# A change to a kernel

A Trainium2 kernel in Tile. Each change is traced through the code before it is run; then its result is given, and at the end why.

## The inputs

From the reference program:

~~~python
D_MODEL = 1024
BATCH = 1
SEQ = 256
DEPTH = 2
HEAD_DIM = 64
CONV_CH = 512
CONV_K = 3
FOX_HEADS = 8
FOX_WIDTH = FOX_HEADS * HEAD_DIM
EVEN_IN = 3 * CONV_CH + 3 * FOX_WIDTH + FOX_HEADS
Q_BLOCK = 128
NSA_GROUPS = 4
NSA_HPG = 4
NSA_HEADS = NSA_GROUPS * NSA_HPG
NSA_WIDTH = NSA_HEADS * HEAD_DIM
NSA_KV = NSA_GROUPS * HEAD_DIM
CMP_LEN = 32
CMP_STRIDE = 16
SLC_LEN = 64
SLC_TOPN = 16
WINDOW = 512
SLC_QCHUNK = 16
ODD_IN = NSA_WIDTH + 6 * NSA_KV + 3 * NSA_HEADS
REL_BUCKETS = 32
REL_MAX_DIST = 128
PEER_HEADS = 8
PEER_NKEYS = 128
PEER_EXPERTS = PEER_NKEYS * PEER_NKEYS
PEER_QDIM = 128
PEER_TOPK = 16
PEER_CHUNK = 128
N_EVEN = (DEPTH + 1) // 2
N_ODD = DEPTH // 2
EPS = 1e-6
NEG_INF = -1e30
FORCE_SCORE = 1e6
SSD_HEADS = 16
SSD_HEAD_DIM = 64
SSD_WIDTH = SSD_HEADS * SSD_HEAD_DIM
SSD_GROUPS = 4
SSD_STATE = 128
CONV_K_2 = 4
SSD_CHUNK = 128
CONV_DIM = SSD_WIDTH + 2 * SSD_GROUPS * SSD_STATE
ATT_HEADS = 16
ATT_HEAD_DIM = 64
ATT_WIDTH = ATT_HEADS * ATT_HEAD_DIM
def setup_inputs(seed=0):
    out = dict(first_inputs(seed))
    for name, value in second_inputs(seed + 1).items():
        if name != "x":
            out[name + "_2"] = value
    return out
def setup_inputs(seed=0):
    import zlib
    import numpy as np
    out = dict(_drawn_inputs(seed))
    spreads = {}
    factors = {'even_q_g': 7.801,
     'even_k_g': 7.219,
     'odd_b_gate': 8.0,
     'odd_q_g': 8.0,
     'odd_k_g': 8.0,
     'odd_cmp_pos': 3.285,
     'ffn1_norm_2': 4.248,
     'd_skip_2': 110.36,
     'ssd_norm_2': 14.15,
     'q_norm_2': 23.1,
     'k_norm_2': 101.307,
     'ffn2_norm_2': 6.113,
     'conv_b_2': 3.493,
     'dt_bias_2': 2.946,
     'a_log_2': 3.393}
    for name, (base, spread) in spreads.items():
        noise = np.random.default_rng([zlib.crc32(name.encode()), seed]).standard_normal(out[name].shape)
        drawn = base * np.exp(spread * noise) if base else spread * noise
        out[name] = jnp.asarray(drawn.astype(out[name].dtype))
    for name, factor in factors.items():
        out[name] = (out[name] * factor).astype(out[name].dtype)
    return out
~~~

## The kernel

This version passes the check below. Parts that the changes do not touch are left out, as marked.

~~~python
from collections import deque
from contextlib import ExitStack, contextmanager
from itertools import chain, islice
import numpy as np
import concourse.bacc as bacc
import concourse.bass as bass
import concourse.tile as tile
from concourse import mybir
from concourse.bass_utils import run_bass_kernel_spmd
F32 = mybir.dt.float32
F32R = mybir.dt.float32r
BF = mybir.dt.bfloat16
# ... lines 13 to 16 left out
OP = mybir.AluOpType
AX = mybir.AxisListType
PSUM = bass.MemoryType.PSUM
DRAM = bass.MemoryType.DRAM
T = 256
D = 1024
NB = 8
EPS = 1e-6
# ... lines 25 to 30 stand in the diff
                    ("ssd_norm", 16), ("conv_w2", 128), ("conv_b2", 32), ("conv_w", 12), ("d_skip", 16),
                    ("e_q_g", 1), ("e_k_g", 1), ("o_q_g", 1), ("o_k_g", 3), ("q_norm2", 2), ("k_norm2", 2),
                    ("b_f", 1), ("b_gate", 1), ("dt_bias", 2), ("a_log", 2), ("pos", 64)):
        SMALL[name] = (at, n)
        at += n
    return at
N_SMALL = _columns()
CONST = {}
def _consts():
    at = 0
# ... lines 41 to 45 left out
class Net:
    def __init__(self, tc, io, ctx):
        self.tc, self.nc, self.io = tc, tc.nc, io
        self.keep = ctx.enter_context(tc.tile_pool(name="keep", bufs=1, reuse_waits="tile"))
        self.bufs = {}
        self.buffers(ctx, w_raw=2, w_hi=3, w_lo=3)
        self.nrm = ctx.enter_context(tc.tile_pool(name="norm", bufs=1, reuse_waits="tile"))
        self.first = ExitStack()
        self.dram = ctx.enter_context(tc.tile_pool(name="dram", bufs=1, space=DRAM))
        self.tmp = self.first.enter_context(tc.tile_pool(name="tmp", bufs=1, reuse_waits="tile"))
        self.nlo = 0
        self.pattern = "VVP"
        self.side = "right"
# ... lines 59 to 63 left out
        cv = io["cvec"]
# ... lines 65 to 79 left out
        self.ident = self.c("ident")
        self.identr = k.tile([16, 16], F32R, name="identr")
# ... lines 82 to 84 left out
        self.esel = self.c("esel")
        self.gsel = self.c("gsel")
# ... lines 87 to 89 left out
    def s(self, name, i=None, n=1, p=128):
        a, w = SMALL[name]
        if i is None:
            return self.sm[:p, a:a + w]
        return self.sm[:p, a + i:a + i + n]
# ... lines 95 to 97 left out
    def in_order(self, *engines):
        bb = self.nc.cur_bb
        start = len(bb.bb.instructions)
        yield
        assert self.nc.cur_bb is bb
        last = {}
        for i in bb.bb.instructions[start:]:
            if i.engine in engines:
                if i.engine in last:
                    self.tc.add_manual_dep(i, last[i.engine], mybir.DependencyInfo(
                        mybir.DependencyClass.NoSync, mybir.DependencyReason.DATA), reason="in_order")
                last[i.engine] = i.name
# ... lines 110 to 122 left out
    def sub(self, out, a, hi, eng=None):
# ... lines 124 to 128 left out
        if eng == "L":
            self.tc.keep_in_program_order(ins)
    def split(self, src, n=D):
        hi = self.buffer("w_hi", [128, D], F32R)
        lo = self.buffer("w_lo", [128, D], F32R)
# ... lines 134 to 146 stand in the diff
        t = self.nrm.tile([128, 1], F32, name="table")
        self.nc.scalar.activation(t, first[1][0][:, :1].bitcast(F32), AF.Abs_reciprocal_sqrt)
        self.pattern, self.nlo = p, 0
    def stage_units(self, ap):
        u, self.ahead = self.ahead or self.units(ap), None
        return u
    def mm3(self, ps, wh, wl, xh, xl, start, stop):
        mm = self.nc.tensor.matmul
        mm(ps, wh, xh, start=start, stop=False, skip_group_check=True)
        mm(ps, wh, xl, start=False, stop=False, skip_group_check=True)
        mm(ps, wl, xh, start=False, stop=stop, skip_group_check=True)
    def gemm(self, ps, w, m=128, x=None):
        self.gemms([ps], [w], m, x)
    def gemms(self, pss, ws, m=128, x=None):
        xh, xl = x or (self.xh, self.xl)
        for c in range(NB):
            for ps, (hi, lo) in zip(pss, ws):
                self.mm3(ps, hi[:, c * m:(c + 1) * m], lo[:, c * m:(c + 1) * m], xh[:, c], xl[:, c],
                         c == 0, c == NB - 1)
    def gemm_rows(self, pss, units, x=None):
        xh, xl = x or (self.xh, self.xl)
        for u in range(4):
            hi, lo = next(units)
            for cc in range(2):
                c = 2 * u + cc
                sl = slice(cc * 512, cc * 512 + 512)
                for tt in range(2):
                    ts = slice(tt * 128, tt * 128 + 128)
                    self.mm3r(pss[tt], xh[:, c, ts], xl[:, c, ts], hi[:, sl], lo[:, sl], c == 0, c == NB - 1)
    def mm3r(self, ps, xh, xl, wh, wl, start, stop):
        mm = self.nc.tensor.matmul
        mm(ps, xh, wh, start=start, stop=False, skip_group_check=True)
        mm(ps, xh, wl, start=False, stop=False, skip_group_check=True)
        mm(ps, xl, wh, start=False, stop=stop, skip_group_check=True)
    def accum(self, acc, w, yh, yl, first, last):
        hi, lo = w
        for n in range(NB):
            sl = slice(n * 128, n * 128 + 128)
            self.mm3(acc[n // 2][:, n % 2], hi[:, sl], lo[:, sl], yh, yl, first and n % 2 == 0, last)
    def accs(self, pool):
        return [pool.tile([128, 2, T], F32, name=f"acc{k}") for k in range(4)]
    def rstd(self, tmp, ps, shape, n, scale=1.0):
        nc = self.nc
        p = shape[0]
        v = tmp.tile([128] + shape[1:], F32, name=f"rs_v{shape[1]}", bufs=1)[:p]
        r = tmp.tile([128] + shape[1:], F32, name=f"rs_r{shape[1]}", bufs=1)[:p]
        nc.scalar.activation(r, ps, AF.Abs_reciprocal_sqrt, bias=self.eps[:p], scale=1.0 / n)
        nc.vector.tensor_scalar(v, ps, 1.0 / n, EPS, op0=OP.mult, op1=OP.add)
        nc.vector.scalar_tensor_tensor(v, v, -0.5 * scale, r, op0=OP.mult, op1=OP.mult)
        nc.vector.tensor_tensor(v, v, r, op=OP.mult)
        nc.vector.scalar_tensor_tensor(v, v, 1.5 * scale, r, op0=OP.add, op1=OP.mult)
        return v
# ... lines 199 to 201 left out
            self.sum = self.nrm.tile([128, T], F32, name="sum", bufs=2)
# ... lines 203 to 207 left out
                sq = self.nrm.tile([128, T], F32, name="sq", bufs=4) if c else self.sum
# ... lines 209 to 229 left out
        hi, lo = (t[:, :, T:] for t in self.wide)
        b = b[:, :, None].to_broadcast([128, NB, 2])
        self.nc.scalar.activation(hi, b, AF.Copy)
        self.nc.vector.tensor_tensor(lo, b, hi.bitcast(F32), op=OP.subtract)
    def first_units(self, pss, units, ps):
        pss = [p[:, :T + 2] for p in pss]
        self.gemms(pss[:2], [next(units), next(units)], x=self.wide)
        p, self.pattern = self.pattern, "L"
        w = next(units)
        self.pattern = p
# ... lines 240 to 245 left out
        t = self.nrm.tile([128, T], F32, name="sq", bufs=4)
        col = tmp.tile([128, 1], F32, name="col", bufs=2)
# ... lines 248 to 250 left out
    def rms(self, ps):
        self.nc.tensor.matmul(ps, self.ones.to_broadcast([128, 128]), self.sum, start=True, stop=True)
        return self.rstd(self.nrm, ps, [128, T], D)
# ... lines 254 to 256 left out
            t = self.nrm.tile([128, T], F32, name="sq", bufs=4)
# ... lines 258 to 261 left out
    def head_stat(self, tmp, ps, src, b, nb, w, start=None, stop=None):
        sq = self.nrm.tile([128, T], F32, name="sq", bufs=4)
        self.nc.scalar.activation(sq[:, :w], src, AF.Square)
        self.nc.tensor.matmul(ps, self.esel[:, 30 - 2 * b:30 - 2 * b + 2 * nb], sq[:, :w],
                              start=b == 0 if start is None else start, stop=b == nb - 1 if stop is None else stop,
                              skip_group_check=True)
# ... lines 268 to 270 left out
    def rows(self, pool, name, src, cut=lambda t: t, shape=None):
        hi, lo = (cut(pool.tile(shape or list(src.shape), F32R, name=name + n)) for n in ("_hi", "_lo"))
        self.nc.vector.tensor_copy(hi, src)
        self.nc.vector.tensor_tensor(lo, src, hi.bitcast(F32), op=OP.subtract)
        return hi, lo
    def spread(self, ps, sel, hi, lo):
        self.nc.tensor.matmul(ps, sel, hi, start=True, stop=False)
        self.nc.tensor.matmul(ps, sel, lo, start=False, stop=True)
    def spread2(self, ps, hl, at, b):
        hi, lo = (h[:, at] if at is not None else h for h in hl)
        self.spread(ps, self.bsel[:hi.shape[0], b * 128:b * 128 + 128], hi, lo)
# ... lines 282 to 307 left out
    def ada_add(self, u0, n):
        sl = slice(u0, u0 + n)
        a = SMALL["ada_b"][0]
        self.nc.vector.tensor_tensor(self.mods[:, sl], self.mods[:, sl], self.sm[:, a + u0:a + u0 + n], op=OP.add)
    def ada_norm(self, layer, half, c0=0, n=NB):
# ... lines 313 to 323 left out
    def residual(self, acc, scale, pool=None, name=None):
        block = self.enter(pool, name) if self.enter else None
        for n in range(NB):
            sc = scale(n) if callable(scale) else scale
            self.nc.vector.scalar_tensor_tensor(self.x[:, n], acc[n // 2][:, n % 2], sc, self.x[:, n], op0=OP.mult,
# ... lines 329 to 335 stand in the diff
        p = W.tile([128, 384], F32, name="p")
        parts = ((0, slice(0, 128)), (1, slice(128, 384)))
        for t, sl in parts:
            nc.vector.tensor_reduce(nm[:, t:t + 1], ps[:, sl], axis=AX.X, op=OP.max, negate=True)
        for t, sl in parts:
# ... lines 341 to 346 left out
        if mult is not None:
            for t, sl in parts:
                nc.vector.scalar_tensor_tensor(p[:, sl], p[:, sl], 1.0, mult[:, sl], op0=OP.mult, op1=OP.mult,
                                               accum_out=sm[:, t:t + 1])
        nc.vector.reciprocal(sm, sm)
# ... lines 352 to 358 stand in the diff
        nc.scalar.activation(pts, pt[:, :384], AF.Copy)
        yield
        mm, pv = nc.tensor.matmul, pv()
        mm(pv[o:o + 64, :], vrow[0], pts[:, 0:256], start=True, stop=False, skip_group_check=True)
        mm(pv[o:o + 64, 128:256], vrow[1], pts[:, 256:384], start=False, stop=True, skip_group_check=True)
    def parts(self, yh, yl, src):
        self.nc.scalar.activation(yh, src, AF.Copy)
        return self.nc.vector.tensor_tensor(yl, src, yh.bitcast(F32), op=OP.subtract).ins
class Flow:
    def __init__(self, E, units, n=0):
        self.E, self.units, self.ahead = E, units, deque()
        self.split(n)
    def split(self, n=1, pattern="V"):
        self.E.pattern, self.E.nlo = pattern, 0
        self.ahead.extend(islice(self.units, n))
    def __next__(self):
        return self.ahead.popleft()
def even_mixer(E):
    nc, tc, io = E.nc, E.tc, E.io
    mm_ = nc.tensor.matmul
    with ExitStack() as ctx:
        S = ctx.enter_context(tc.tile_pool(name="ev", bufs=1, reuse_waits="tile"))
        W = ctx.enter_context(tc.tile_pool(name="evw", bufs=2, reuse_waits="tile"))
        A = ctx.enter_context(tc.tile_pool(name="ada1", bufs=3, reuse_waits="tile"))
        yh = S.tile([128, NB, T], F32R, name="yh")
        yl = S.tile([128, NB, T], F32R, name="yl")
        qk = S.tile([128, 8, T], F32, name="qk")
        E.load_bsel(S)
        maskb = S.tile([128, 384], BF, name="maskb")
        nc.gpsimd.dma_start(maskb, io["causal"])
        identb = S.tile([128, 128], BF, name="identb")
# ... lines 390 to 407 left out
        flow = Flow(E, chain(E.stage_units(io["even_in"]), E.units(io["even_out"])), 1)
        with tc.tile_pool(name="acc", bufs=1, space=PSUM, reuse_waits="tile") as pool:
# ... lines 410 to 415 left out
                t = E.nrm.tile([128, T], F32, name="sq", bufs=4)
# ... lines 417 to 425 left out
        with ExitStack() as ctx2:
            at = ctx.enter_context(tc.tile_pool(name="at", bufs=2, space=PSUM, reuse_waits="tile"))
            pvp = ctx.enter_context(tc.tile_pool(name="pv", bufs=1, space=PSUM, reuse_waits="tile"))
            E.tp = ctx.enter_context(tc.tile_pool(name="tp", bufs=1, space=PSUM, reuse_waits="tile"))
            mm = ctx2.enter_context(tc.tile_pool(name="mm", bufs=3, space=PSUM, reuse_waits="tile"))
            st = ctx2.enter_context(tc.tile_pool(name="st", bufs=1, space=PSUM, reuse_waits="tile"))
            nc.vector.tensor_copy(identb, E.ident)
            v = S.tile([128, 2, 512], F32, name="v")
            rows = [mm.tile([128, 512], F32, name="mm") for _ in range(2)]
            stat = st.tile([16, 2, T], F32, name="stat")
            gate = mm.tile([128, T], F32, name="mm")
# ... lines 437 to 442 left out
                sq = E.nrm.tile([128, T], F32, name="sq", bufs=4)
                nc.scalar.activation(sq, qk[:, u], AF.Square)
                squares.append((u, sq))
            def stats():
                while squares:
                    u, sq = squares.popleft()
                    mm_(stat[:8, u // 4], E.esel[:, 30 - 2 * (u % 4):38 - 2 * (u % 4)], sq, start=u == 0,
                        stop=u % 4 == 3, skip_group_check=True)
# ... lines 451 to 486 left out
            def spread(blk):
                ps = at.tile([128, 2, T], F32, name="at")
                for k in range(2):
                    E.spread2(ps[:, k], r, k, blk)
                for k in range(2):
                    u = 4 * k + blk
                    nc.vector.scalar_tensor_tensor(qk[:, u], qk[:, u], E.s("e_k_g" if k else "e_q_g", 0), ps[:, k],
                                                   op0=OP.mult, op1=OP.mult)
            pvs = []
            def sums(h):
                if h % 2 == 0:
                    pvs.append(pvp.tile([128, T], F32, name="pv"))
                return pvs[-1]
            def head(h, between):
                blk, o = h // 2, h % 2 * 64
                ps = at.tile([128, 384], F32, name="at")
# ... lines 503 to 528 left out
                ps = mm.tile([128, T], F32, name="mm")
# ... lines 530 to 532 left out
                    cc = W.tile([128, T], F32, name="cc")
# ... lines 534 to 537 left out
                    cv = W.tile([128, T], F32, name="cv")
# ... lines 539 to 548 left out
        with tc.tile_pool(name="acc", bufs=1, space=PSUM, reuse_waits="tile") as ap:
# ... lines 550 to 559 left out
        E.ada_left = ADA[2 * E.ada_at:]
def log1p(E, out, e, t):
    nc = E.nc
    nc.vector.tensor_scalar(t, e, 1.0, None, op0=OP.add)
    nc.scalar.activation(out, t, AF.Ln)
    nc.vector.scalar_tensor_tensor(e, t, 1.0, e, op0=OP.subtract, op1=OP.subtract)
    nc.vector.reciprocal(t, t)
    nc.vector.tensor_tensor(e, e, t, op=OP.mult)
    nc.vector.tensor_tensor(out, out, e, op=OP.subtract)
def ffn(E, i, half):
    nc, tc, io = E.nc, E.tc, E.io
    with ExitStack() as ctx:
        W = ctx.enter_context(tc.tile_pool(name="ffw", bufs=2, reuse_waits="tile"))
        acc = E.accs(ctx.enter_context(tc.tile_pool(name="acc", bufs=1, space=PSUM, side=E.side, reuse_waits="tile")))
        mm = ctx.enter_context(tc.tile_pool(name="mm", bufs=4, space=PSUM, side=E.other(), reuse_waits="tile"))
        units = E.stage_units(io[f"ffn{half}_{i}"])
# ... lines 576 to 591 left out
        for k in range(NF):
            pg = mm.tile([128, T], F32, name="mm")
            pu = mm.tile([128, T], F32, name="mm")
# ... lines 595 to 605 left out
            if k > 1:
                E.gemm(pu, next(units))
                drain(*ready.pop(0))
# ... lines 609 to 612 left out
def peer(E, l):
    nc, tc, io = E.nc, E.tc, E.io
    NJ, TB = 128, 4
    with ExitStack() as ctx:
        K = ctx.enter_context(tc.tile_pool(name="pk", bufs=1, reuse_waits="tile"))
        mm = ctx.enter_context(tc.tile_pool(name="mm", bufs=2, space=PSUM, reuse_waits="tile"))
        g2 = ctx.enter_context(tc.tile_pool(name="g2", bufs=2, space=PSUM, reuse_waits="tile"))
        acc = E.accs(ctx.enter_context(tc.tile_pool(name="acc", bufs=1, space=PSUM, reuse_waits="tile")))
        ring = K.tile([128, NJ, T], F32, name="ring")
        V = ctx.enter_context(tc.tile_pool(name="wv", bufs=3, reuse_waits="tile"))
# ... lines 623 to 625 left out
        E.ups, E.begun, E.weighed, E.summing = 0, 0, 0, False
# ... lines 627 to 629 left out
                    yield mm.tile([128, T], F32, name="mm")
# ... lines 631 to 633 left out
        bank = banks()
        ahead, later, waits, evacs = deque(), deque(), [], []
# ... lines 636 to 649 left out
                t = E.nrm.tile([128, T], F32, name="sq", bufs=4)
# ... lines 651 to 662 left out
        def take(shape, dtype=F32):
# ... lines 664 to 676 left out
        cv = take([2, 8, 16])
# ... lines 678 to 701 left out
        E.pattern = "P"
        E.first_units(firsts, wq, g2.tile([128, T], F32, name="g2"))
# ... lines 704 to 706 left out
            q = E.nrm.tile([128, T], F32, name="sq", bufs=4)
# ... lines 708 to 800 left out
                def turned():
                    vector.tensor_copy(IT, tr[:, 0])
                    vector.tensor_copy(JT, tr[:, 1])
                    vector.tensor_copy(G1, tr2[:, 0])
                    vector.tensor_tensor(G2, tr2[:, 0], G1, op=OP.subtract)
# ... lines 806 to 831 left out
                oj = E.nrm.tile([128, 128, TB], F16, name="sum", bufs=2)
                o1 = V.tile([128, 128, TB], F16, name="wl")
                o2 = E.nrm.tile([128, 128, TB], F16, name="sq", bufs=4)
# ... lines 835 to 844 left out
        pieces, due, pattern, weighing = routing(), 0.0, "P", 0
# ... lines 846 to 873 left out
        E.summing = True
        E.pattern, E.nlo = "VP", 0
# ... lines 876 to 881 left out
        E.pattern = "VP"
# ... lines 883 to 886 left out
    nc, io = E.nc, E.io
    mm_ = nc.tensor.matmul
    with E.tc.tile_pool(name="odb", bufs=1, reuse_waits="tile") as B:
# ... lines 890 to 900 left out
        ps = pool.tile([128, 512], F32, name="tp")
        for k in range(3):
            mm_(ps[:16, :384], tb[:, k], oh[:, :384], start=k == 0, stop=k == 2)
        line = B.tile([16, 384], F32, name="line")
        nc.vector.tensor_copy(line, ps[:16, :384])
        E.lines = E.dram.tile([16, 384], F32, name="lines")
        nc.gpsimd.dma_start(E.lines, line)
        ps = pool.tile([128, 2, 16, 16], F32, name="tp")
# ... lines 909 to 916 left out
        E.biasc = E.dram.tile([128, 512], F32, name="biasc_d")
        nc.gpsimd.dma_start(E.biasc, biasc.rearrange("p t h n -> p (t h n)"))
def odd_mixer(E):
    nc, tc, io = E.nc, E.tc, E.io
    mm_ = nc.tensor.matmul
    with ExitStack() as ctx:
        S = ctx.enter_context(tc.tile_pool(name="od", bufs=1, reuse_waits="tile"))
        W = ctx.enter_context(tc.tile_pool(name="odw", bufs=3, reuse_waits="tile"))
# ... lines 925 to 927 left out
        at = ctx.enter_context(tc.tile_pool(name="at", bufs=2, space=PSUM, reuse_waits="tile"))
        pvp = ctx.enter_context(tc.tile_pool(name="pv", bufs=1, space=PSUM, reuse_waits="tile"))
        tp = ctx.enter_context(tc.tile_pool(name="tp", bufs=1, space=PSUM, reuse_waits="tile"))
# ... lines 931 to 942 left out
        if True:
            mm = ctx3.enter_context(tc.tile_pool(name="mm", bufs=3, space=PSUM, reuse_waits="tile"))
            st = ctx3.enter_context(tc.tile_pool(name="st", bufs=1, space=PSUM, reuse_waits="tile"))
# ... lines 946 to 1060 left out
        def attend(a):
# ... lines 1062 to 1089 left out
            for j in range(4):
                u = a * 4 + j
                pv = pvp.tile([128, T], F32, name="pv")
                for hf in range(2):
# ... lines 1094 to 1119 left out
                    for br in range(2):
                        pt = tp.tile([128, 384], F32, name="tp")
# ... lines 1122 to 1131 left out
                        mm_(pv[o:o + 64, 128:], vr[:, 1, vs], pts[:, 256:], start=False, stop=False,
                            skip_group_check=True)
# ... lines 1134 to 1140 left out
        acc = E.accs(ctx.enter_context(tc.tile_pool(name="acc", bufs=1, space=PSUM, reuse_waits="tile")))
        attend(1)
        E.pattern = "P"
        units = E.units(io["odd_out"])
# ... lines 1145 to 1149 left out
def second_mixer(E, i):
    nc, tc, io = E.nc, E.tc, E.io
    mm_ = nc.tensor.matmul
    at0 = SMALL["mix_norm"][0] + 8 * i
    with ExitStack() as ctx:
        S = ctx.enter_context(tc.tile_pool(name="sx", bufs=1, reuse_waits="tile"))
# ... lines 1156 to 1169 stand in the diff
        nc.scalar.dma_start(masks, io["dilate"])
# ... lines 1171 to 1341 stand in the diff
STAGES = ("ada0", "even", "peer0", "odd", "peer1") + tuple(f"{n}_{i}" for i in range(2) for n in ("ffn1", "mix", "ffn2"))
def build(tc, io, out, stages=STAGES):
    with ExitStack() as ctx:
        E = Net(tc, io, ctx)
        ctx.push(E.first)
# ... lines 1347 to 1353 left out
        for i in range(2):
            for h in (1, 2):
                todo[f"ffn{h}_{i}"] = (f"ffn{h}_{i}", (f"ffn{h}_norm", 8 * i), lambda E, i=i, h=h: ffn(E, i, h))
            todo[f"mix_{i}"] = (f"mix_{i}_in", ("mix_norm", 8 * i), lambda E, i=i: second_mixer(E, i))
# ... lines 1358 to 1364 stand in the diff
                k = ("even", "peer0", "odd", "peer1").index(name)
                E.ab = E.ada_norm(k // 2, k % 2)
                E.shift(E.mods[:, k * 24:k * 24 + 8])
                return E.norm_start(E.ab[0], None)
# ... lines 1369 to 1372 left out
        with tc.tile_pool(name="norm_ps", bufs=1, space=PSUM) as pool:
# ... lines 1374 to 1376 left out
        for name, nxt in zip(names, names[1:] + [None]):
            if name == "odd" and "lines" in stages:
                with tc.tile_pool(name="tp", bufs=1, space=PSUM, reuse_waits="tile") as tp:
# ... lines 1380 to 1512 left out
def kernel(**inputs):
    arrays = layout(inputs)
    nc = bacc.Bacc("TRN2", target_bir_lowering=False, num_devices=1, dynamic_dma_scratch_size=4096)
    io = {n: nc.dram_tensor(n, a.shape, mybir.dt.from_np(a.dtype), kind="ExternalInput").ap() for n, a in arrays.items()}
# ... lines 1517 to 1522 left out
~~~

## The check

Each version is built for the chip and then run in the instruction-level simulator with its race detector on. The run must end, and the outputs must be finite and agree with the reference within bounds. A version can fail by a data race, a semaphore race, a deadlock, NaN or inf, wrong values, a read of memory that it has not written, or a refusal by the build. The simulator fills memory that was never written with NaN and refuses most reads of bytes that still belong to an earlier tile. Tile gives a tile its slot at its first write; tiles of one tag take their slots in the order in which the code first writes them, while other ready work may be reordered; a deadlock over slots is found when the kernel is built.

## Change 1, to the kernel above

~~~diff
--- before.py
+++ after.py
@@ -25,6 +25,7 @@
 NEG = -1e30
 SMALL = {}
 ADA = [b for c in range(8) for b in (8 + c, c)] + list(range(16, 96))
+MIX_IN = list(range(12)) + [12, 13, 20, 14, 15, 21, 16, 17, 22, 18, 19, 23]
 def _columns():
     at = 0
     for name, n in (("ada_b", 96), ("norm_g", 32), ("ffn1_norm", 16), ("mix_norm", 16), ("ffn2_norm", 16),
@@ -134,13 +135,13 @@
         self.nc.scalar.activation(hi[:, :n], src, AF.Copy)
         self.sub(lo[:, :n], src, hi[:, :n].bitcast(F32))
         return hi, lo
-    def units(self, ap):
-        for k in range(ap.shape[0]):
+    def units(self, ap, order=None):
+        for k in order or range(ap.shape[0]):
             t = self.load(ap[k])
             for j in range(2):
                 yield self.split(t[:, j * D:(j + 1) * D])
-    def prefetch(self, ap):
-        u = self.units(ap)
+    def prefetch(self, ap, order=None):
+        u = self.units(ap, order)
         p, self.pattern, self.nlo = self.pattern, "VP", 0
         first = [next(u), next(u)]
         self.ahead = chain(first, u)
@@ -329,7 +330,7 @@
                                                 op1=OP.add)
             if block:
                 block(n)
-    def attend(self, W, ps, mult, vrow, pv, o, between=None):
+    def attend(self, W, ps, mult, vrow, pv, o, between=None, tp=None):
         nc = self.nc
         nm = W.tile([128, 2], F32, name="nm")
         sm = W.tile([128, 2], F32, name="sm")
@@ -352,7 +353,7 @@
         for t, sl in parts:
             nc.scalar.activation(p[:, sl], p[:, sl], AF.Copy, scale=sm[:, t:t + 1])
         yield
-        pt = self.tp.tile([128, 512], F32, name="tp")
+        pt = tp() if tp else self.tp.tile([128, 512], F32, name="tp")
         for k in range(3):
             nc.tensor.transpose(pt[:, k * 128:k * 128 + 128], p[:, k * 128:k * 128 + 128], self.ident)
         pts = W.tile([128, 384], F32, name="pts")
@@ -1156,14 +1157,15 @@
         W = ctx.enter_context(tc.tile_pool(name="sxw", bufs=2, reuse_waits="tile"))
         yh = S.tile([128, 16, T], F32R, name="yh")
         yl = S.tile([128, 16, T], F32R, name="yl")
+        order = ctx.enter_context(ExitStack())
         at = ctx.enter_context(tc.tile_pool(name="at", bufs=2, space=PSUM, side=E.side, reuse_waits="tile"))
         pvp = ctx.enter_context(tc.tile_pool(name="pv", bufs=1, space=PSUM, side=E.side, reuse_waits="tile"))
-        E.tp = tp = ctx.enter_context(tc.tile_pool(name="tp", bufs=1, space=PSUM, side=E.side, reuse_waits="tile"))
+        tp = ctx.enter_context(tc.tile_pool(name="tp", bufs=1, space=PSUM, side=E.side, reuse_waits="tile"))
         ctx2 = ctx.enter_context(ExitStack())
         mm = ctx2.enter_context(tc.tile_pool(name="mm", bufs=3, space=PSUM, side=E.other(), reuse_waits="tile"))
         st = ctx2.enter_context(tc.tile_pool(name="st", bufs=1, space=PSUM, side=E.other(), reuse_waits="tile"))
         scale = lambda c: E.sm[:, at0 + c:at0 + c + 1]
-        units = E.stage_units(io[f"mix_{i}_in"])
+        bank = lambda: mm.tile([128, T], F32, name="mm")
         qk = S.tile([128, 16, T], F32, name="qk")
         tc.keep_in_program_order(E.load_bsel(S))
         masks = S.tile([128, 512], F32, name="masks")
@@ -1171,171 +1173,271 @@
         mult, tri = masks[:, :384], masks[:, 384:]
         maskb = S.tile([128, 384], BF, name="maskb")
         nc.gpsimd.dma_start(maskb, io["dilate_mask"])
+        dw = W.tile([128, 128], F32, name="dw", bufs=1)
+        nc.scalar.dma_start(dw, io[f"mix_{i}_dt"])
         identb = S.tile([128, 128], BF, name="identb")
-        nc.vector.tensor_copy(identb, E.ident)
         v = S.tile([128, 2, D], F32, name="v")
         xn = yh[:, :NB], yl[:, :NB]
+        xs = S.tile([128, 8, T], F32, name="xs")
+        bc = S.tile([128, 8, T], F32, name="bc")
+        z = S.tile([128, 8, T], F32, name="z")
+        cbm = S.tile([128, 4, 384], F32, name="cbm")
+        skip = S.tile([128, 8], F32, name="skip")
+        flow = Flow(E, chain(E.stage_units(io[f"mix_{i}_in"]), E.units(io[f"mix_{i}_out"])), 2)
+        order.enter_context(E.in_order(*(e.engine for e in (nc.tensor, nc.vector, nc.scalar, nc.sync))))
         stat = st.tile([16, 2, T], F32, name="stat")
-        for u in range(0, 16, 2):
-            pss = [mm.tile([128, T], F32, name="mm"),
-                   pvp.tile([128, T], F32, name="pv") if u == 2 else mm.tile([128, T], F32, name="mm")]
-            ws = [next(units) for _ in range(2)]
-            if u == 0:
-                E.gemms(pss, ws)
-                rms = E.rms(tp.tile([128, T], F32, name="tp"))
+        squares = deque()
+        def scaled(u, ps):
+            nc.vector.tensor_tensor(qk[:, u], ps, rms, op=OP.mult)
+            sq = E.nrm.tile([128, T], F32, name="sq", bufs=4)
+            nc.scalar.activation(sq, qk[:, u], AF.Square)
+            squares.append((u, sq))
+        def stats():
+            while squares:
+                u, sq = squares.popleft()
+                mm_(stat[:, u // 8], E.esel[:, 30 - 2 * (u % 8):46 - 2 * (u % 8)], sq, start=u == 0, stop=u % 8 == 7,
+                    skip_group_check=True)
+        def normal(c):
+            t = E.nrm.tile([128, T], F32, name="sum", bufs=2)
+            nc.vector.scalar_tensor_tensor(t, E.x[:, c], scale(c), rms, op0=OP.mult, op1=OP.mult)
+            E.parts(xn[0][:, c], xn[1][:, c], t)
+        first = [bank(), bank(), bank(), pvp.tile([128, T], F32, name="pv")]
+        flow.split()
+        E.gemms(first[:2], [next(flow), next(flow)])
+        flow.split(3)
+        E.gemm(first[2], next(flow))
+        rms = E.rms(tp.tile([128, T], F32, name="tp"))
+        flow.split()
+        E.gemm(first[3], next(flow))
+        flow.split()
+        for u in range(4):
+            scaled(u, first[u])
+        nc.vector.tensor_copy(identb, E.ident)
+        for u in range(4, 16):
+            ps = bank()
+            E.gemm(ps, next(flow))
+            stats()
+            flow.split()
+            scaled(u, ps)
+            if u < 12:
+                normal(u - 4)
+        dt, acum = (S.tile([16, T], F32, name=n) for n in ("dt", "acum"))
+        e, t1, l, one = (t[:, k] for t in (S.tile([16, 2, T], F32, name=n) for n in ("s_hi", "s_lo"))
+                         for k in range(2))
+        zero, ea = (S.tile([16, 1], F32, name=n) for n in ("zero", "ea"))
+        rel = S.tile([16, 128], F32, name="rel")
+        col = S.tile([128, 5, 16], F32, name="col")
+        acums = []
+        def steps():
+            db = E.s("dt_bias", i, p=16)
+            ps = at.tile([128, T], F32, name="at")
+            E.gemm(ps[:16], E.split(dw, 128), 16, xn)
+            nc.vector.memset(one, 1.0)
+            nc.scalar.activation(t1, ps[:16], AF.Abs, bias=db)
+            nc.scalar.activation(e, t1, AF.Exp, scale=-1.0)
+            nc.vector.tensor_scalar(zero, e[:, :1], 0.0, None, op0=OP.mult)
+            nc.scalar.activation(ea, E.s("a_log", i, p=16), AF.Exp, bias=zero)
+            nc.vector.tensor_scalar(dt, ps[:16], db, 0.0, op0=OP.add, op1=OP.max)
+            yield
+            log1p(E, l, e, t1)
+            yield
+            nc.vector.tensor_tensor(dt, dt, l, op=OP.add)
+            nc.vector.tensor_scalar(e, dt, ea, -1.0, op0=OP.mult, op1=OP.mult)
+            for c in range(2):
+                sl = slice(c * 128, c * 128 + 128)
+                nc.vector.tensor_tensor_scan(acum[:, sl], one[:, sl], e[:, sl], 0.0, op0=OP.mult, op1=OP.add)
+            nc.vector.tensor_scalar(rel, acum[:, :128], acum[:, 127:128], None, op0=OP.subtract)
+            acums.extend(E.rows(S, "acum", acum))
+            yield
+            ps = at.tile([128, 5, 16], F32, name="at")
+            for k, src in enumerate((acum[:, :128], rel, acum[:, 128:], dt[:, :128], dt[:, 128:])):
+                nc.tensor.transpose(ps[:, k], src, E.ident[:16, :16])
+            nc.vector.tensor_copy(col, ps)
+        heads, pvs, turns = {}, [], [0]
+        def turned():
+            turns[0] += 1
+            return (tp, st)[turns[0] % 2].tile([128, 512], F32, name=("tp", "stat")[turns[0] % 2])
+        def spread(blk):
+            ps = at.tile([128, 2, T], F32, name="at")
             for k in range(2):
-                if u:
-                    E.gemm(pss[k], ws[k])
-                nc.vector.tensor_tensor(qk[:, u + k], pss[k], rms, op=OP.mult)
-                E.head_stat(W, stat[:, u // 8], qk[:, u + k], (u + k) % 8, 8, T, start=u + k == 0,
-                            stop=(u + k) % 8 == 7)
-            if u == 2:
-                for c in range(NB):
-                    t = E.nrm.tile([128, T], F32, name="sq", bufs=4)
-                    nc.vector.scalar_tensor_tensor(t, E.x[:, c], scale(c), rms, op0=OP.mult, op1=OP.mult)
-                    E.parts(xn[0][:, c], xn[1][:, c], t)
-                dw = W.tile([128, 128], F32, name="dw", bufs=1)
-                nc.scalar.dma_start(dw, io[f"mix_{i}_dt"])
-                ps = at.tile([128, T], F32, name="at")
-                E.gemm(ps[:16], E.split(dw, 128), 16, xn)
-                dt, acum = (S.tile([16, T], F32, name=n) for n in ("dt", "acum"))
-                e, t1, l, one = (t[:, k] for t in (S.tile([16, 2, T], F32, name=n) for n in ("r_hi", "r_lo"))
-                                 for k in range(2))
-                db = E.s("dt_bias", i, p=16)
-                nc.vector.memset(one, 1.0)
-                nc.scalar.activation(t1, ps[:16], AF.Abs, bias=db)
-                nc.scalar.activation(e, t1, AF.Exp, scale=-1.0)
-                zero, ea = (S.tile([16, 1], F32, name=n) for n in ("zero", "ea"))
-                nc.vector.tensor_scalar(zero, e[:, :1], 0.0, None, op0=OP.mult)
-                nc.scalar.activation(ea, E.s("a_log", i, p=16), AF.Exp, bias=zero)
-                nc.vector.tensor_scalar(dt, ps[:16], db, 0.0, op0=OP.add, op1=OP.max)
-                log1p(E, l, e, t1)
-                nc.vector.tensor_tensor(dt, dt, l, op=OP.add)
-                nc.vector.tensor_scalar(e, dt, ea, -1.0, op0=OP.mult, op1=OP.mult)
-                for c in range(2):
-                    sl = slice(c * 128, c * 128 + 128)
-                    nc.vector.tensor_tensor_scan(acum[:, sl], one[:, sl], e[:, sl], 0.0, op0=OP.mult, op1=OP.add)
-                rel = S.tile([16, 128], F32, name="rel")
-                nc.vector.tensor_scalar(rel, acum[:, :128], acum[:, 127:128], None, op0=OP.subtract)
-                ps = at.tile([128, 5, 16], F32, name="at")
-                for k, src in enumerate((acum[:, :128], rel, acum[:, 128:], dt[:, :128], dt[:, 128:])):
-                    nc.tensor.transpose(ps[:, k], src, E.ident[:16, :16])
-                col = S.tile([128, 5, 16], F32, name="col")
-                nc.vector.tensor_copy(col, ps)
-                acum = E.rows(S, "acum", acum)
-        r = E.rstd(W, stat, [16, 2, T], 64)
-        nc.vector.tensor_scalar(r[:, 0], r[:, 0], 0.125, None, op0=OP.mult)
-        r = E.rows(S, "r", r)
+                E.spread2(ps[:, k], r, k, blk)
+            for k in range(2):
+                u = 8 * k + blk
+                nc.vector.scalar_tensor_tensor(qk[:, u], qk[:, u], E.s("k_norm2" if k else "q_norm2", i), ps[:, k],
+                                               op0=OP.mult, op1=OP.mult)
+        def sums(h):
+            if h % 2 == 0:
+                pvs.append(pvp.tile([128, T], F32, name="pv"))
+            return pvs[-1]
+        def head(h, between):
+            blk, o = h // 2, h % 2 * 64
+            ps = at.tile([128, 384], F32, name="at")
+            mm_(ps, identb, maskb, start=True, stop=False, skip_group_check=True)
+            mm_(ps[:, 0:128], qk[o:o + 64, blk, 0:128], qk[o:o + 64, 8 + blk, 0:128], start=False, stop=False,
+                skip_group_check=True)
+            mm_(ps[:, 128:384], qk[o:o + 64, blk, 128:256], qk[o:o + 64, 8 + blk], start=False, stop=True,
+                skip_group_check=True)
+            heads[h] = E.attend(W, ps, mult, [v[:, tt, h * 64:h * 64 + 64] for tt in range(2)], lambda: sums(h), o,
+                                between, turned)
+            next(heads[h])
+        def tick(t):
+            if t < 16:
+                if t % 2 == 0:
+                    spread(t // 2)
+            if 1 <= t < 17:
+                head(t - 1, lambda: t > 1 and next(heads[t - 2], None))
+            elif t == 17:
+                next(heads[15], None)
+            if 3 <= t < 19:
+                next(heads[t - 3], None)
+                if (t - 3) % 2:
+                    blk = (t - 3) // 2
+                    E.parts(yh[:, 8 + blk], yl[:, 8 + blk], pvs[-1])
+        ticks, slots, at_slot = iter(range(19)), 27, [0, 0]
+        def slot():
+            at_slot[0] += 1
+            while at_slot[1] * slots < at_slot[0] * 19 and at_slot[1] < 19:
+                tick(at_slot[1])
+                at_slot[1] += 1
+        pieces = steps()
         for half in range(2):
             pv = [mm.tile([128, 512], F32, name="mm") for _ in range(2)]
-            E.gemm_rows(pv, units, xn)
+            for u in range(4):
+                hi, lo = next(flow)
+                for cc in range(2):
+                    c = 2 * u + cc
+                    sl = slice(cc * 512, cc * 512 + 512)
+                    for tt in range(2):
+                        ts = slice(tt * 128, tt * 128 + 128)
+                        E.mm3r(pv[tt], xn[0][:, c, ts], xn[1][:, c, ts], hi[:, sl], lo[:, sl], c == 0, c == NB - 1)
+                stats()
+                flow.split()
+                if half == 0 and u == 0:
+                    r = E.rstd(W, stat, [16, 2, T], 64)
+                    nc.vector.tensor_scalar(r[:, 0], r[:, 0], 0.125, None, op0=OP.mult)
+                    r = E.rows(S, "r", r)
+                elif half == 0 or u == 0:
+                    next(pieces, None)
+                else:
+                    slot()
             for tt in range(2):
                 nc.scalar.activation(v[:, tt, half * 512:half * 512 + 512], pv[tt], AF.Copy)
-        for blk in range(8):
-            for u in (blk, 8 + blk):
-                ps = at.tile([128, T], F32, name="at")
-                E.spread2(ps, r, u // 8, u % 8)
-                nc.vector.scalar_tensor_tensor(qk[:, u], qk[:, u], E.s("q_norm2" if u < 8 else "k_norm2", i), ps,
-                                               op0=OP.mult, op1=OP.mult)
-            pv = pvp.tile([128, T], F32, name="pv")
-            for hf in range(2):
-                h, o = 2 * blk + hf, 64 * hf
-                ps = at.tile([128, 384], F32, name="at")
-                mm_(ps, identb, maskb, start=True, stop=False, skip_group_check=True)
-                mm_(ps[:, 0:128], qk[o:o + 64, blk, 0:128], qk[o:o + 64, 8 + blk, 0:128], start=False, stop=False,
-                    skip_group_check=True)
-                mm_(ps[:, 128:384], qk[o:o + 64, blk, 128:256], qk[o:o + 64, 8 + blk], start=False, stop=True,
-                    skip_group_check=True)
-                for _ in E.attend(W, ps, mult, [v[:, tt, h * 64:h * 64 + 64] for tt in range(2)], lambda: pv, o):
-                    pass
-            E.parts(yh[:, 8 + blk], yl[:, 8 + blk], pv)
-        xs = S.tile([128, 8, T], F32, name="xs")
-        bc = S.tile([128, 8, T], F32, name="bc")
-        cbm = S.tile([128, 4, 384], F32, name="cbm")
-        skip = S.tile([128, 8], F32, name="skip")
         nc.vector.tensor_scalar(skip, E.s("d_skip", i * 8, 8), 0.5, None, op0=OP.mult)
+        later = deque()
         def silu2(dst, src):
             th = W.tile([128, T], F32, name="th")
             nc.scalar.activation(th, src, AF.Tanh, scale=0.5)
             nc.vector.scalar_tensor_tensor(dst, th, 1.0, src, op0=OP.add, op1=OP.mult)
-        for u in range(16):
-            E.pattern = "VVP" if u < 8 else "V"
-            ps = mm.tile([128, T], F32, name="mm")
-            E.gemm(ps, next(units), x=xn)
-            cv = W.tile([128, T], F32, name="cv")
-            k = i * 64 + u * 4
-            nc.scalar.activation(cv, ps, AF.Identity, bias=E.s("conv_b2", i * 16 + u), scale=E.s("conv_w2", k + 3))
-            for j in (2, 1, 0):
-                d = 3 - j
-                nc.vector.scalar_tensor_tensor(cv[:, d:], ps[:, :T - d], E.s("conv_w2", k + j), cv[:, d:],
-                                               op0=OP.mult, op1=OP.add)
-            silu2(bc[:, u] if u < 8 else xs[:, u - 8], cv)
-            if u == 7:
-                for g in range(4):
-                    ps = tp.tile([128, 384], F32, name="tp")
-                    mm_(ps[:, :256], bc[:, g, :128], bc[:, 4 + g], start=True, stop=False, skip_group_check=True)
-                    mm_(ps[:, 256:], bc[:, g, 128:], bc[:, 4 + g, 128:], start=False, stop=True,
-                        skip_group_check=True)
-                    cv3, ps3 = (t.rearrange("p (a l) -> p a l", a=3) for t in (cbm[:, g], ps))
-                    nc.vector.scalar_tensor_tensor(cv3[:, 0::2], ps3[:, 0::2], 0.25,
-                                                   tri[:, None, :].to_broadcast([128, 2, 128]), op0=OP.mult, op1=OP.mult)
-                    nc.scalar.activation(cv3[:, 1], ps3[:, 1], AF.Copy, scale=0.25)
-                xr = S.tile([128, 2, D], F32, name="bc")
-            elif u >= 8 and u % 4 == 3:
-                for tt in range(2):
-                    ps = tp.tile([128, 512], F32, name="tp")
-                    for k in range(4):
-                        nc.tensor.transpose(ps[:, k * 128:k * 128 + 128], xs[:, u - 11 + k, tt * 128:tt * 128 + 128],
-                                            E.ident)
-                    nc.scalar.activation(xr[:, tt, (u - 11) * 128:(u - 7) * 128], ps, AF.Copy, scale=0.5)
-        z = S.tile([128, 8, T], F32, name="v")
-        E.pattern = "VVP"
-        for u in range(8):
-            ps = mm.tile([128, T], F32, name="mm")
-            E.gemm(ps, next(units), x=xn)
-            silu2(z[:, u], ps)
+        def products(g):
+            ps = turned()[:, :384]
+            mm_(ps[:, :256], bc[:, g, :128], bc[:, 4 + g], start=True, stop=False, skip_group_check=True)
+            mm_(ps[:, 256:], bc[:, g, 128:], bc[:, 4 + g, 128:], start=False, stop=True, skip_group_check=True)
+            cv3, ps3 = (t.rearrange("p (a l) -> p a l", a=3) for t in (cbm[:, g], ps))
+            nc.vector.scalar_tensor_tensor(cv3[:, 0::2], ps3[:, 0::2], 0.25,
+                                           tri[:, None, :].to_broadcast([128, 2, 128]), op0=OP.mult, op1=OP.mult)
+            nc.scalar.activation(cv3[:, 1], ps3[:, 1], AF.Copy, scale=0.25)
+        xr = []
+        def across(u, tt):
+            if not xr:
+                xr.append(S.tile([128, 2, D], F32, name="bc"))
+            ps = turned()
+            for k in range(4):
+                nc.tensor.transpose(ps[:, k * 128:k * 128 + 128], xs[:, u + k, tt * 128:tt * 128 + 128], E.ident)
+            nc.scalar.activation(xr[0][:, tt, u * 128:(u + 4) * 128], ps, AF.Copy, scale=0.5)
+        for p in MIX_IN[12:]:
+            for u in (2 * p - 24, 2 * p - 23):
+                ps = bank()
+                E.gemm(ps, next(flow), x=xn)
+                if later:
+                    later.popleft()()
+                flow.split()
+                if u < 16:
+                    cv = W.tile([128, T], F32, name="cv")
+                    k = i * 64 + u * 4
+                    nc.scalar.activation(cv, ps, AF.Identity, bias=E.s("conv_b2", i * 16 + u),
+                                         scale=E.s("conv_w2", k + 3))
+                    for j in (2, 1, 0):
+                        d = 3 - j
+                        nc.vector.scalar_tensor_tensor(cv[:, d:], ps[:, :T - d], E.s("conv_w2", k + j), cv[:, d:],
+                                                       op0=OP.mult, op1=OP.add)
+                    silu2(bc[:, u] if u < 8 else xs[:, u - 8], cv)
+                    if u == 7:
+                        later.extend(lambda g=g: products(g) for g in range(4))
+                    elif u >= 8 and u % 4 == 3:
+                        later.extend(lambda tt=tt, u=u: across(u - 11, tt) for tt in range(2))
+                else:
+                    silu2(z[:, u - 16], ps)
+                slot()
+        assert at_slot[1] == 19
+        while later:
+            later.popleft()()
         ctx2.close()
         acc = E.accs(ctx.enter_context(tc.tile_pool(name="acc", bufs=1, space=PSUM, side=E.other(), reuse_waits="tile")))
         stat = tp.tile([16, 2, T], F32, name="tp")
-        for blk in range(8):
-            g = blk // 2
+        ms = {}
+        def decay(h):
+            ps = at.tile([128, T], F32, name="at")
+            E.spread(ps, E.identr[:, h:h + 1].to_broadcast([16, 128]), *acums)
+            m = ms[h] = W.tile([128, 384], F32, name="m", bufs=3)
+            for k, sl in enumerate((slice(0, 128), slice(128, 256), slice(128, 256))):
+                nc.scalar.activation(m[:, k * 128:k * 128 + 128], ps[:, sl], AF.Relu, bias=col[:, k, h:h + 1],
+                                     scale=-1.0)
+            nc.scalar.activation(m, m, AF.Exp, scale=-1.0)
+            for k, sl in enumerate((slice(0, 256), slice(256, 384))):
+                nc.vector.scalar_tensor_tensor(m[:, sl], m[:, sl], col[:, 3 + k, h:h + 1], cbm[:, h // 4, sl],
+                                               op0=OP.mult, op1=OP.mult)
+        def states(blk):
             pv = pvp.tile([128, T], F32, name="pv")
             for hf in range(2):
                 h, o = 2 * blk + hf, 64 * hf
-                ps = at.tile([128, T], F32, name="at")
-                E.spread(ps, E.identr[:, h:h + 1].to_broadcast([16, 128]), *acum)
-                m = W.tile([128, 384], F32, name="m")
-                for k, sl in enumerate((slice(0, 128), slice(128, 256), slice(128, 256))):
-                    nc.scalar.activation(m[:, k * 128:k * 128 + 128], ps[:, sl], AF.Relu, bias=col[:, k, h:h + 1],
-                                         scale=-1.0)
-                nc.scalar.activation(m, m, AF.Exp, scale=-1.0)
-                for k, sl in enumerate((slice(0, 256), slice(256, 384))):
-                    nc.vector.scalar_tensor_tensor(m[:, sl], m[:, sl], col[:, 3 + k, h:h + 1], cbm[:, g, sl],
-                                                   op0=OP.mult, op1=OP.mult)
-                hs = slice(h * 64, h * 64 + 64)
-                mm_(pv[o:o + 64], xr[:, 0, hs], m[:, :256], start=True, stop=False, skip_group_check=True)
-                mm_(pv[o:o + 64, 128:], xr[:, 1, hs], m[:, 256:], start=False, stop=True, skip_group_check=True)
+                m, hs = ms.pop(h), slice(h * 64, h * 64 + 64)
+                mm_(pv[o:o + 64], xr[0][:, 0, hs], m[:, :256], start=True, stop=False, skip_group_check=True)
+                mm_(pv[o:o + 64, 128:], xr[0][:, 1, hs], m[:, 256:], start=False, stop=True, skip_group_check=True)
             y = W.tile([128, T], F32, name="y")
             nc.vector.scalar_tensor_tensor(y, xs[:, blk], skip[:, blk:blk + 1], pv, op0=OP.mult, op1=OP.add)
             nc.vector.scalar_tensor_tensor(z[:, blk], y, 0.5, z[:, blk], op0=OP.mult, op1=OP.mult)
             sq = E.nrm.tile([128, T], F32, name="sq", bufs=4)
             nc.scalar.activation(sq, z[:, blk], AF.Square)
-            mm_(stat[:4, 0], E.gsel[:, 3 - g:7 - g], sq, start=blk == 0, stop=blk == 7)
-        E.pattern = "P"
-        units = E.units(io[f"mix_{i}_out"])
-        for k in range(8, 16):
-            E.accum(acc, next(units), yh[:, k], yl[:, k], k == 8, False)
-        r = E.rows(S, "r", E.rstd(E.nrm, stat[:4, 0], [4, T], 256), lambda t: t[:4, 0], [16, 2, T])
+            squares.append((blk, sq))
+        def gated():
+            while squares:
+                blk, sq = squares.popleft()
+                g = blk // 2
+                mm_(stat[:4, 0], E.gsel[:, 3 - g:7 - g], sq, start=blk == 0, stop=blk == 7)
+        def out(k):
+            E.accum(acc, next(flow), yh[:, k], yl[:, k], k == 8, k == 7)
+            flow.split()
+        decay(0)
+        decay(1)
         for blk in range(8):
+            if blk < 6:
+                out(8 + blk)
+            gated()
+            if blk < 7:
+                decay(2 * blk + 2)
+            states(blk)
+            if blk < 7:
+                decay(2 * blk + 3)
+        out(14)
+        gated()
+        r = E.rows(S, "s", E.rstd(E.nrm, stat[:4, 0], [4, T], 256), lambda t: t[:4, 0], [16, 2, T])
+        out(15)
+        def finish(blk):
             g = blk // 2
             if blk % 2 == 0:
-                ps = at.tile([128, T], F32, name="at")
-                E.spread(ps, E.identr[:4, g:g + 1].to_broadcast([4, 128]), *r)
+                spreads.append(at.tile([128, T], F32, name="at"))
+                E.spread(spreads[-1], E.identr[:4, g:g + 1].to_broadcast([4, 128]), *r)
             y = W.tile([128, T], F32, name="y")
-            nc.vector.scalar_tensor_tensor(y, z[:, blk], E.s("ssd_norm", i * 8 + blk), ps, op0=OP.mult, op1=OP.mult)
+            nc.vector.scalar_tensor_tensor(y, z[:, blk], E.s("ssd_norm", i * 8 + blk), spreads[-1], op0=OP.mult,
+                                           op1=OP.mult)
             E.parts(yh[:, blk], yl[:, blk], y)
+        spreads = []
+        finish(0)
         for blk in range(8):
-            E.accum(acc, next(units), yh[:, blk], yl[:, blk], False, blk == 7)
+            if blk < 7:
+                finish(blk + 1)
+            out(blk)
+        order.close()
         E.pattern = "VVP"
         E.residual(acc, 1.0)
         E.side = E.other()
@@ -1358,7 +1460,7 @@
         def enter(name, pool=None, tile=None):
             ap, scale, _ = todo[name]
             if name != "even":
-                E.prefetch(io[ap] if isinstance(ap, str) else ap)
+                E.prefetch(io[ap] if isinstance(ap, str) else ap, MIX_IN if name[:3] == "mix" else None)
             if name == "even":
                 return E.norm_start(None, pool.tile([128, T], F32, name=tile))
             if not scale:
~~~

### Trace

1. Hunks in order.
- `MIX_IN` is a new 24-entry list.
- `units`/`prefetch` take an `order`.
- `attend` takes `tp`, a callable giving the transpose bank.
- The mixer opens an `order` stack and drops `E.tp`; `bank` draws from tag `mm`.
- The body is rewritten around `Flow`, with lookahead over `w_hi`/`w_lo`. `E.in_order` is set on tensor, vector, scalar and sync. `z` gets its own 8 KiB, `s_hi`/`s_lo` are new tags, `m` has 3 slots, and `st` is reused through `turned`.
- `enter` passes `MIX_IN` for mix stages.

2. Does `MIX_IN` match the consumer? Entries 0 to 11 give 24 units: 16 for q/k and 8 for the two v halves (4 each). Then `u in (2 * p - 24, 2 * p - 23)`: p=12 gives 0,1; p=13 gives 2,3; p=20 gives 16,17 (z); p=19 gives 14,15; p=23 gives 22,23. Every block appears once. `mix_out` follows in the chain and is taken as 8..15, then 0..7, as before. The indices agree.

3. Do the generators line up? `steps` has three yields, so four pieces, taken at half 0 u=1,2,3 and half 1 u=0. `slot()` runs at half 1 u=1,2,3 and 24 times later, 27 in all, so `slots` matches. Slot 1 runs tick 0; by the last, which has 27*19, tick 18 has run. Head h is begun at tick h+1, moved at h+2 by `between` (head 15 by a direct `next`), and its PV runs at h+3. Where `between` is called inside `attend` is left out. Tick 3 comes at slot 5 (81 < 95), after both v halves are copied. `acums` and `col` are filled by half 1 u=0, before `decay`.

4. Are reused tags safe? The second `bc` tile (`xr`) is first written in `across`. `later` is FIFO, and all four `products` precede the first `across`, so the reads of the old `bc` come first in code. `s_hi`/`s_lo` hold e, t1, l, one until the scan; `rows(S, "s", ...)` rewrites them much later. `turned` takes `stat` only from the first head on, after `E.rstd(W, stat, ...)` has read it. These close.

5. PSUM: at 2, pv 1, tp 1, mm 3, st 1 is eight banks. `later` is drained before `ctx2.close()`, and `acc` takes the four freed. For `m` with 3 slots: decay(0), (1), (2) fill it, states(0) frees two, decay(3) follows. No cycle there.

6. Weight slots: `self.buffers(ctx, w_raw=2, w_hi=3, w_lo=3)` gives three. Units are named A, B, C and so on. `Flow(..., 2)` holds A, B. `flow.split()` makes A, B, C: three slots full. `E.gemms(first[:2], ...)` consumes A, B. `flow.split(3)` writes D, E, F: D in A's slot, E in B's, F in C's. F waits for the gemm of C, which comes next in code. Is that already a cycle? Gemm C needs only C's split and the third `mm` bank, and the tensor queue has no wait on F. So it proceeds.

7. Continuing: ahead is D, E, F. `E.rms` follows, its matmul on tensor and its arithmetic on scalar and vector behind F. `flow.split()` writes G into D's slot and waits for gemm D. Gemm D goes to the `pv` bank and needs nothing after G, so it runs. Ahead is E, F, G.

8. The next `flow.split()` writes H into E's slot. Gemm E is the one at u=4, since `next(flow)` there pops E. Between them stands `for u in range(4): scaled(u, first[u])`, whose first instruction is `nc.vector.tensor_tensor(qk[:, u], ps, rms, op=OP.mult)`. Can gemm E run before these? Its `ps = bank()` is the fourth `mm` tile, while `first[0]`, `first[1]`, `first[2]` hold the three slots. It must wait until `scaled(0)` has read `first[0]`.

9. Can `scaled(0)` run before H's split? With pattern "V" the low part is taken to be a vector subtract (the body of `sub` is left out; `split` sets `self.E.pattern, self.E.nlo = pattern, 0`). `E.in_order` chains each vector instruction to the one before, so `scaled(0)` stands behind H's subtract. That subtract needs the `w_lo` slot held by E until gemm E. So:
- H's subtract waits for gemm E;
- gemm E waits for an `mm` bank, hence for `scaled(0)`;
- `scaled(0)` waits for H's subtract.
The loop is closed. The priority of other work cannot break it, because the vector order is forced.

10. Could a larger count apply? `buffers` itself and part of `build` are left out, and a later call with more slots is not visible. The printed count is three.

11. A second place with the same excess: through the u loop the lookahead stays at four (pop one, split one). In `steps`, `E.split(dw, 128)` takes a further weight slot while four units are ahead, and its gemm precedes all of theirs on tensor. Five slots would be needed; with three or four it also waits for a gemm queued behind its own.

12. Space: growth is about 8 KiB for `z`, 4 KiB for `s_hi`/`s_lo`, 1.5 KiB for `m`. The total cannot be formed from the printed lines. The PSUM operands keep their engines: matmuls write PSUM, scalar and vector evacuate it, and the Trainium skill's rule against GpSimd in PSUM is not touched.

13. Weighing: indices, generator counts and tag reuse close. The lookahead does not: `flow.split(3)` leaves four units ahead on three slots, and with forced vector order the first q/k evacuation cannot start. This holds on every schedule and is met at slot allocation while building. The forecast is a deadlock; the one reservation is a possible hidden enlargement of `w_hi`/`w_lo`.

Verdict before the run: it deadlocks (chance of passing: 24 in 100).

### Result

The version deadlocked.

~~~text
DeadlockException: Deadlock detected!
Tile w_hi_27854 (needed by I-27856, InstActivation from kernel.py::135) is waiting for a slot of tag 'w_hi' (without tag= or offset=, a tile's tag is its name) of pool 'w_hi1' (bufs=3); all of that tag's slots are held by w_hi_27756, w_hi_27821, w_hi_27849.
Tile w_raw_28096 (needed by I-28097, InstDMACopy from kernel.py::122) is waiting for a slot of tag 'w_raw' (without tag= or offset=, a tile's tag is its name) of pool 'w_raw0' (bufs=2); all of that tag's slots are held by w_raw_27900, w_raw_28001.
If the tiles on a line above must be live at the same time, raise bufs= for their tag or give some of them another tag.
  line 1620, in kernel: with tile.TileContext(nc) as tc:
~~~

## Trying a fix

Step 11 found it: w_hi_27854, split at kernel.py::135, likely belongs to `E.split(dw, 128)`. It lies five numbers past w_hi_27849: one split's four, then the `at` tile. The operand needs slots outside the lookahead; its w_raw_28096 line is likely just backlog.

~~~diff
--- before.py
+++ after.py
@@ -1232,5 +1232,5 @@
             db = E.s("dt_bias", i, p=16)
             ps = at.tile([128, T], F32, name="at")
-            E.gemm(ps[:16], E.split(dw, 128), 16, xn)
+            E.gemm(ps[:16], E.rows(S, "acum", dw), 16, xn)
             nc.vector.memset(one, 1.0)
             nc.scalar.activation(t1, ps[:16], AF.Abs, bias=db)
~~~

The small operand no longer needs a lookahead slot. Its parts take 512 bytes each under `acum_hi` and `acum_lo`, already 1 KiB each, so space does not grow; `acums` is first written after the `dw` product. The remaining lookahead pops one unit and splits one, provided hidden slots cover four units, against step 9. The high part is now rounded on vector. A later fault in the long unrun body is the main risk. Chance of passing: 66 in 100.

The patched version passed the check.

The run confirms that the build ends and the outputs agree once `dw` draws no lookahead slot; it does not show how many slots the left-out lines give, which the forecast guessed. The patched version was not run on a chip. It cures the fault and keeps the lookahead. It gives up the high part's copy on scalar, now on vector. "Needs slots outside the lookahead" is too strong: holding back one `flow.split()` before `steps` could also free a slot.

## Why change 1 failed

A tile that needs a slot cannot wait on a reader that is forced behind its own consumer. The rule comes from the code plus the message: by half 0, u=1, 22 units are split and 18 multiplied, and the reader that would free a slot is the v gemm at u=2, which `E.in_order` holds behind the `dw` gemm on tensor.

In the earlier passing kernel the same call was safe. Units were pulled with `next(units)` at use, and the u=2 pair was already multiplied, so no weight unit was held unread ahead of dw.

On a chip. The build stops while the instructions are being ordered, so no program exists and nothing reaches a chip.

The trace in hindsight. The outcome came by a wrong cause; the real one stands in step 11, as a second place.

Step 9, "The loop is closed", is false: the patched version keeps those lookahead lines and builds. Step 13, "four units ahead on three slots", is false: four are ahead, but they fit. The holder list shows why: 27756 to 27821 spans 65 numbers, about the code of two units with their gemms, so one unit's tile is likely in another pool than 'w_hi1'. The words in step 13 that "the first q/k evacuation cannot start" are false for the same reason. The slot assignments in steps 6 to 8 rest on the same count of three: with a fourth slot, "F in C's" with its wait for the gemm of C, "writes G into D's slot" and "writes H into E's slot" are false, as F would take B's slot, G C's and H D's, each already multiplied. What step 8 says of the `mm` banks holds. The enlargement itself is in left-out lines, which step 10 flagged; step 9 also guessed the body of `sub`.

Step 11 holds where it says "Five slots would be needed". The pass also covers the doubts on `between` and on space.

To carry over. When a change adds lookahead on a shared slot tag and forces engine order, count the units ahead at every other user of that tag, and check whether the freeing reader is ordered behind that user's own consumer.
